# A change to a kernel

A Trainium2 kernel in raw Bass. Each change is traced through the code before it is run; then its result is given, and at the end why.

## The inputs

From the reference program:

~~~python
D_MODEL = 1024
BATCH = 1
SEQ = 128
DEPTH = 2
DEC_BATCH = 1
DEC_SEQ = 512
PAST_LEN = 128
GRID_W = 64
HEAD_DIM = 64
N_Q_HEADS = 8
N_KV_HEADS = 2
Q_PER_KV = N_Q_HEADS // N_KV_HEADS
ATTN_W = N_Q_HEADS * HEAD_DIM
KV_W = N_KV_HEADS * HEAD_DIM
WINDOW = 128
BLOCK = 128
ATTN_SCALE = 0.125
ROPE_THETA = 10000.0
NEG = -1e30
RWKV_HEADS = 4
RWKV_W = RWKV_HEADS * HEAD_DIM
DECAY_RANK = 64
ICLR_RANK = 64
GATE_RANK = 128
SHIFT_WIDTH = 3
DECAY_SCALE = 0.6065306597126334
GN_EPS = 64e-5
RWKV_IN_W = 3 * RWKV_W + GATE_RANK + 2 * DECAY_RANK + 2 * ICLR_RANK
RWKV_SPLITS = (RWKV_W, 2 * RWKV_W, 3 * RWKV_W, 3 * RWKV_W + GATE_RANK,
               3 * RWKV_W + GATE_RANK + 2 * DECAY_RANK)
FNET_GROUPS = 4
FNET_W = FNET_GROUPS * HEAD_DIM
MIX_W = ATTN_W + RWKV_W + FNET_W
IN_W = ATTN_W + 2 * KV_W + RWKV_IN_W + FNET_W
IN_SPLITS = (ATTN_W, ATTN_W + KV_W, ATTN_W + 2 * KV_W, ATTN_W + 2 * KV_W + RWKV_IN_W)
D_FF = -(-8 * D_MODEL // (3 * 256)) * 256
RMS_EPS = 1e-6
~~~

The reference program's inputs, by name, type and shape:

~~~text
x_prompt: float32 [1, 128, 1024]
x_sample: float32 [1, 512, 1024]
cache_k: float32 [1, 2, 128, 2, 64]
cache_v: float32 [1, 2, 128, 2, 64]
state_rwkv: float32 [1, 2, 2, 4, 64, 64]
c: float32 [1, 1024]
c_ctx: float32 [1024]
w_ada: float32 [2, 1024, 6144]
b_ada: float32 [2, 6144]
norm_mix_g: float32 [2, 1024]
norm_ffn_g: float32 [2, 1024]
w_in: float32 [2, 1024, 2176]
w_out: float32 [2, 1024, 1024]
attn_sink: float32 [2, 8]
rwkv_shift_w: float32 [2, 3, 1152]
rwkv_w0: float32 [2, 2, 256]
rwkv_w_up: float32 [2, 2, 64, 256]
rwkv_a0: float32 [2, 2, 256]
rwkv_a_up: float32 [2, 2, 64, 256]
rwkv_g_up: float32 [2, 128, 256]
rwkv_k_k: float32 [2, 256]
rwkv_k_a: float32 [2, 256]
rwkv_r_k: float32 [2, 4, 64]
rwkv_ln_g: float32 [2, 256]
rwkv_ln_b: float32 [2, 256]
ffn_w_in: float32 [2, 1024, 5632]
ffn_w_out: float32 [2, 2816, 1024]
norm_final_g: float32 [1024]
~~~

## The kernel

This version passes the check below. Parts that the changes do not touch are left out, as marked.

~~~python
import math
import numpy as np
import concourse.bass as bass
from concourse import mybir
from contextlib import ExitStack
D = 1024
NC_ = 128
NL = 512
T = NL + NC_
DEPTH = 2
KT = D // 128
DFF = 2816
# ... lines 13 to 97 left out
FIRST_SPLITS = (FFN0 + 1, FFN0, FFN0 + 2, FFN0 + 3)
SPLIT_AT = {u: FFN0 + FIRST_SPLITS.index(u) if u in FIRST_SPLITS else u for u in range(NUNIT)}
# ... lines 100 to 209 left out
def build(nc, I, O):
# ... lines 211 to 217 left out
    with ctx:
# ... lines 219 to 255 left out
        tables_ = sb("root_table", [128, 3])
        root_table, sigmoid_table, exp_table = (tables_[:, i:i + 1] for i in range(3))
# ... lines 258 to 260 left out
        eps = sb("eps", [128, 3])
# ... lines 262 to 449 left out
        mn_zero = sem("mn_zero")
# ... lines 451 to 668 left out
        def _(e):
            own = Own(e, pool_own)
            nc.gpsimd.memset(eps[:, 0:1], RMS_EPS).then_inc(mn_zero, 1)
            nc.gpsimd.memset(eps[:, 1:2], 1e-12).then_inc(mn_zero, 1)
            nc.gpsimd.memset(eps[:, 2:3], GN_EPS).then_inc(mn_zero, 1)
            nc.gpsimd.memset(ones[:, :], 1.0).then_inc(mn_zero, 1)
            nc.gpsimd.memset(csil[:, :, :], 0.0).then_inc(mn_zero, 1)
            params(e, 0)
            e.wait_ge(mn_zero, 5)
            e.wait_ge(xT_ps, 11)
            for l in range(DEPTH):
# ... lines 680 to 765 left out
                for u in FIRST_SPLITS:
                    weight_low(u)
                    if u == FIRST_SPLITS[0]:
# ... lines 769 to 778 left out
        def _(e):
# ... lines 780 to 804 left out
            for l in range(DEPTH):
# ... lines 806 to 847 left out
                def warm(n, bank=6):
                    for _ in range(n):
                        mm(ps[bank][:, 0:256], ident, mats[:, 0:2, :], start=True, stop=True)
# ... lines 851 to 877 left out
                def unit(u, order, total, first=0, by_halves=False):
                    name, ck, g, nk = UNITS[u]
                    if first == 0:
                        begin(name)
                        e.wait_ge(wl_ready.sem, wl_ready.upto(l, SPLIT_AT[u] + 1))
                    i, lat, cx = acc_item(name)
                    which = 0 if u < NPROJ else 1
                    hi, lo = ((in_hi, in_lo) if which == 0 else (h_hi, h_lo)) if name[0] != "f2" else (hid_hi, hid_lo)
                    if name[0] == "out":
                        hi, lo = row_hi, row_lo
                    w_hi, w_lo = unit_weights(l, u)[2:]
                    def operands(k, p):
                        v = (lo[:, ROW_LO[k], :] if lo is row_lo else lo[:, k, :]) if p == 2 else (
                            hi[k] if hi is row_hi else hi[:, k, :])
                        return (w_lo if p == 1 else w_hi)[:, k, :], v
                    if by_halves:
                        for n, (k, p) in enumerate(order):
                            w, v = operands(k, p)
                            last = mm(lat[:, 0:TH], w, v[:, 0:TH], start=(n == 0), stop=(n == total - 1))
                        last.then_inc(half_ps(), 1)
                        for n, (k, p) in enumerate(order):
                            w, v = operands(k, p)
                            last = mm(cx[:, 0:TH], w, v[:, TH:T], start=(n == 0), stop=(n == total - 1))
                        last.then_inc(acc_ready(), 1)
                        return last
                    for n, (k, p) in enumerate(order, first):
                        if u in (0, FFN0) and p == 0:
                            e.wait_ge(h_ready.sem, h_ready.upto(l, which * KT + k + 1))
                        if u in (0, FFN0) and p == 2:
                            e.wait_ge(hl_ready.sem, hl_ready.upto(l, which * KT + k + 1))
                        if name[:2] == ("f2", 0) and p == 0:
                            e.wait_ge(hid_split.sem, hid_split.upto(l, PARTS[name[2]][0] + k + 1))
                        if u == NPROJ and p == 0:
                            e.wait_ge(row_high.sem, row_high.upto(l, ROW_AT[k] + 1))
                        if u == NPROJ and p == 2:
                            e.wait_ge(row_low.sem, row_low.upto(l, ROW_AT[k] + 1))
                        w, v = operands(k, p)
                        mm(lat[:, 0:TH], w, v[:, 0:TH], start=(n == 0), stop=(n == total - 1))
                        last = mm(cx[:, 0:TH], w, v[:, TH:T], start=(n == 0), stop=(n == total - 1))
                    if first + len(order) == total:
                        last.then_inc(acc_ready(), 1)
                    return last
                def first_two(u):
                    n = 0
                    for k in (0, 1, 2, 3, -1, 4, -2, 5, -3, 6, 7):
                        step = [(k, 0), (k, 1)] if k >= 0 else [(-k - 1, 2)]
                        unit(u, step, 3 * KT, n)
                        unit(u + 1, step, 3 * KT, n)
                        n += len(step)
                    rest = [(k, 2) for k in range(3, KT)]
                    unit(u, rest, 3 * KT, n)
                    unit(u + 1, rest, 3 * KT, n)
                def whole(u, by_halves=False):
                    nk = UNITS[u][3]
                    unit(u, [(k, p) for k in range(nk) for p in range(3)], 3 * nk, by_halves=by_halves)
                def product(si, q):
                    n, w_hi, w_lo = fast_slot(si, q)
                    v_hi, v_lo, _ = fast_in(q)
                    bank = ps[5] if q in (A12, S1_, S4_) else ps[6 + si % 2]
                    e.wait_ge(bl_ready.sem, bl_ready.upto(l, 7 * si + q + 1))
                    if si == 0 and q in T_AT:
                        e.wait_ge(t_split.sem, t_split.upto(l, T_AT[q] + 1))
                    if q == A11 and si >= 2:
                        e.wait_ge(ps_taken.sem, ps_taken.upto(l, 4 * (si - 1)))
                    if q == A12 and si >= 1:
                        e.wait_ge(ps_taken.sem, ps_taken.upto(l, 4 * (si - 1) + 3))
                    if q in (S2_, S3_, S4_):
                        e.wait_ge(ps_copied.sem, ps_copied.upto(l, 3 * si + {S2_: 1, S3_: 2, S4_: 3}[q]))
                    if q in (S1_, A22):
                        e.wait_ge(ps_taken.sem, ps_taken.upto(l, 4 * si + {S1_: 1, A22: 2}[q]))
                    for k in range(4):
                        for p in range(3):
                            last = mm(bank[:, 0:TH], (w_lo if p == 1 else w_hi)[:, k, :],
                                      (v_lo if p == 2 else v_hi)[:, k, :],
                                      start=(q in (A11, A12, S1_) and k == 0 and p == 0),
                                      stop=(k == 3 and p == 2), skip_group_check=True)
                    last.then_inc(sp_done(), 1)
                def small():
                    e.wait_ge(ld_prow[l], 16 * 15)
                    lat, cx = begin(("small", 0))
                    tr(lat[:, 0:NPR], prow[:, :], ident[0:NPR, 0:NPR]).then_inc(acc_ready(), 1)
                if l == 0:
                    e.wait_ge(xT_sb[0], 5)
                    e.wait_ge(xT_sb[1], 5)
                    for k in range(2):
                        head_part(k)
                    small()
                    ada_rows(0, l)
                    for k in range(2, KT):
                        head_part(k)
                    ada_cols(0, l)
                    ada_rows(1, l)
                    ada_cols(1, l)
                    inverse(0)
                else:
                    small()
                def swap(r):
                    if r >= 2:
                        e.wait_ge(swap_read.sem, swap_read.upto(l, r - 1))
                    e.wait_ge(rot_raw.sem, rot_raw.upto(l, r + 1))
                    mm(ps[6 + r % 2][:, :], swapm, raw[:, r % 2, 0:NL], start=True, stop=True).then_inc(swap_ps(), 1)
                if l > 0:
                    warm(4)
                if l > 0:
                    inverse(0)
                if l > 0:
                    ada_rows(4, l)
                    first_two(0)
                else:
                    warm(4)
                    taken_in = [0, 0]
                    def head_units(tiles, passes):
                        for k in tiles:
# ... lines 991 to 997 stand in the diff
                    ada_cols(2, l)
                    head_units((0, 1), (2,))
                    ada_rows(3, l)
                    head_units((2, 3), (2,))
                    ada_cols(3, l)
                    head_units((4, 5), (0, 1))
                    head_units((4, 5), (2,))
                    head_units((6, 7), (0, 1))
                    head_units((6, 7), (2,))
                    ada_rows(4, l)
                for m in range(2, 9):
                    whole(UNIT_OF[("rw", m)])
                    if m % 2 == 0 and m < 8 - moved(l):
                        ada_cols(3 + m // 2, l)
                    if m % 2 == 1 and m < 7:
                        ada_rows(4 + m // 2, l)
                    if m == 7 and not moved(l):
                        ada_rows(7, l)
                if not moved(l):
                    ada_cols(7, l)
                def lora_rows(kind, t):
                    which, src = {"w": (0, 7), "a": (1, 8)}[kind]
                    for d in range(2):
                        lat, cx = begin((kind, t, d))
                        both(lat, cx, lora[64 * d:64 * d + 64, which, 128 * t:128 * t + 128], 0, 1,
                             ush[64 * d:64 * d + 64, src, :]).then_inc(acc_ready(), 1)
                whole(UNIT_OF[("q", 0)])
                whole(UNIT_OF[("q", 1)])
                swap(0)
                e.wait_ge(lora_in.sem, lora_in.upto(l, 1))
                lora_rows("w", 0)
                whole(UNIT_OF[("q", 2)])
                swap(1)
                whole(UNIT_OF[("q", 3)])
                swap(2)
                whole(UNIT_OF[("k", 0)])
                swap(3)
                whole(UNIT_OF[("v", 0)])
                swap(4)
                whole(UNIT_OF[("fn", 0)])
                e.wait_ge(kk_sq.sem, kk_sq.upto(l, 2))
                for t in range(2):
                    last = quarters(KK_SUM[t], ones64[:, 48:80], 0, 1, rate_sq[t])
                last.then_inc(kk_ps(), 1)
                e.wait_ge(swap_read.sem, swap_read.upto(l, 5))
                ada_rows(8 - moved(l), l)
                fn1 = [(k, 2) for k in range(KT)] + [(k, p) for k in range(KT) for p in range(2)]
                unit(UNIT_OF[("fn", 1)], fn1[:KT], 3 * KT).then_inc(lo_read(), 1)
                ada_cols(8 - moved(l), l)
                unit(UNIT_OF[("fn", 1)], fn1[KT:14], 3 * KT, KT)
                e.wait_ge(kk_inv.sem, kk_inv.upto(l, 2))
                for t in range(2):
                    spread(*KINV[t], rate_sq[t][:, 0:QW]).then_inc(kinv_ps(), 1)
                unit(UNIT_OF[("fn", 1)], fn1[14:20], 3 * KT, 14)
                e.wait_ge(kinv_taken.sem, kinv_taken.upto(l, 2))
                for d in range(2):
                    both(*KINV[d], lora[64 * d:64 * d + 64, 1, 0:128], 0, 1,
                         ush[64 * d:64 * d + 64, 8, :]).then_inc(a0_ps(), 1)
                unit(UNIT_OF[("fn", 1)], fn1[20:], 3 * KT, 20)
                lat, cx = begin(("kvT", 0))
                taken(e, l, ("v", 0))
                for t in range(4):
                    tr(lat[:, 128 * t:128 * t + 128], vraw[:, 128 * t:128 * t + 128], ident)
                tr(cx[:, 0:128], vraw[:, NL:T], ident)
                tr(cx[:, 128:256], kt[:, NL:T], ident)
                e.wait_ge(ld_par.sem, ld_par.upto(l, ld_par.per))
                tr(cx[:, 256:384], ckv[:, 0, :], ident).then_inc(acc_ready(), 1)
                e.wait_ge(a0_taken.sem, a0_taken.upto(l, 2))
                ada_rows(9 - moved(l), l)
                def ft1(t):
                    lat, cx = begin(("ft1", t))
                    for f in range(2):
                        out = lat[:, 256 * f:256 * f + 256]
                        if t < 2:
                            mm(out, uf[:, f, 1 + 128 * t:129 + 128 * t], chan_table[:, 0:256], start=True, stop=False)
                            last = mm(out, turned_in[:, f, 128 * t:128 * t + 128], chan_table[:, 256:512],
                                      start=False, stop=True)
                        else:
                            mm(out, uf[:, f, NL:T], chan_table[:, 0:256], start=True, stop=True)
                            last = mm(cx[:, f:f + 1], chan_table[:, 0:128], uf[:, f, 0:1], start=True, stop=True)
# ... lines 1078 to 1219 left out
                def recurrence(first, last_group, items_before, pairs_before):
# ... lines 1221 to 1235 left out
                    for g in range(first, last_group):
# ... lines 1237 to 1392 left out
                        order = y_order(group)
                        for i, (p, ht, d, t, hf, ck) in enumerate(chain_steps(group)):
                            n = [q[0] for q in group].index(p)
                            if i in factors_at(g):
                                quads(factors_at(g)[i])
                            e.wait_ge(qmn_sb.sem, qmn_sb.upto(l, base + n + 1))
                            slot, need = PLAN[(ht, g, d, ck)]
                            if need is None and g == CTX_GROUP:
                                e.wait_ge(ctx_zero.sem, ctx_zero.upto(l, 1))
                            elif need is None:
                                e.wait_ge(s0_sb.sem, s0_sb.upto(l, 2 * ht + d + 1))
                            else:
                                e.wait_ge(st_sb.sem, st_sb.upto(l, need))
                            if needs_state(ck, d):
                                for o in rows_of:
                                    last = mm(ps[2 * p + 1 - hf][o, 256:320], MN[o, p, 0, hf, :], St[ht][o, d, slot, :],
                                              start=False, stop=True, skip_group_check=True)
                                last.then_inc(st_ps(), 1)
                                nchain[0] += 1
                            for o in rows_of:
                                last = mm(ps[2 * p + hf][o, 192:256], St[ht][o, d, slot, :], Qt[p][o, hf, :],
                                          start=False, stop=True, skip_group_check=True)
                            seen[p] = seen.get(p, 0) + 1
                            if seen[p] == 2:
                                last.then_inc(y_ps(), 1)
                            if g in (0, 3) and i in (4, 5):
                                n = i - 4
                                assert GROUPS[g + 1][n][0] == order[n][0]
                                e.wait_ge(y_sb.sem, y_sb.upto(l, base + n + 1))
                                token_tiles(g + 1, n)
                            if g in (0, 3) and i in (6, 7):
                                products(g + 1, i - 6)
                                ahead_ = 2
                            if g == len(GROUPS) - 1 and i in (6, 7):
                                e.wait_ge(y_sb.sem, y_sb.upto(l, base + 2))
                                unit(NPROJ, early[2 * (i - 6):2 * (i - 5)], 3 * KT, 2 * (i - 6))
                    e.wait_ge(st_sb.sem, st_sb.upto(l, nchain[0]))
                    e.wait_ge(y_sb.sem, y_sb.upto(l, len(GROUPS[0]) * last_group))
                recurrence(0, CTX_GROUP, ITEM_AT[("out", 0)], NATT_A)
                attention(NATT_A, NATT, ITEM_AT[("out", 0)], 0, CTX_GROUP)
                recurrence(CTX_GROUP, len(GROUPS), ITEM_AT[("out", 0)], NATT)
                ahead = l + 1 if l + 1 < DEPTH else None
                def post_begin(name):
                    i, lat, cx = post_item(name)
                    if i >= 2:
                        e.wait_ge(post_free[i % 2].sem, post_free[i % 2].upto(l, i // 2))
                    return lat, cx
                for t in range(2):
                    lat, cx = post_begin(("mean", t))
                    both(lat, cx, mean64, 0, 1, ush[:, 2 + t, :]).then_inc(post_ready(), 1)
                unit(NPROJ, early[in_chain:n0], 3 * KT, in_chain)
                for t in range(2):
                    lat, cx = post_begin(("var", t))
                    e.wait_ge(ysq_ready.sem, ysq_ready.upto(l, t + 1))
                    quarters(lat, mean64[:, 48:80], 0, 1, e01[:, t, :]).then_inc(post_ready(), 1)
                unit(NPROJ, early[n0:], 3 * KT, n0)
                unit(NPROJ + 1, early[:n1], 3 * KT)
                for t in range(2):
                    lat, cx = post_begin(("vinv", t))
                    e.wait_ge(var_inv.sem, var_inv.upto(l, t + 1))
                    spread(lat, cx, e01[:, t, 0:QW]).then_inc(post_ready(), 1)
                for a, b, t in ((n1, n2, 0), (n2, n3, 1), (n3, len(early), None)):
                    unit(NPROJ + 1, early[a:b], 3 * KT, a)
                    if t is not None:
                        lat, cx = post_begin(("g", t))
                        both(lat, cx, lora[:, 2, 128 * t:128 * t + 128], 0, 1, ush[:, 6, :]).then_inc(post_ready(), 1)
                post_taken(e, l, ("g", 0))
                post_taken(e, l, ("g", 1))
                if ahead:
                    ada_rows(0, ahead)
                unit(NPROJ, late, 3 * KT, len(early))
                unit(NPROJ + 1, late, 3 * KT, len(early))
                for m in range(2, KT):
                    unit(NPROJ + m, early + late, 3 * KT, by_halves=(m == KT - 1))
                    if ahead and m == 3:
                        ada_cols(0, ahead)
                        ada_rows(1, ahead)
                    if ahead and m == 5:
                        ada_cols(1, ahead)
                        ada_rows(2, ahead)
# ... lines 1473 to 1481 stand in the diff
                else:
                    warm(3)
                inverse(1)
                if ahead:
                    warm(4, 3)
                else:
                    ada_rows(11, l)
                first_two(FFN0)
                if ahead:
                    ada_cols(3, ahead)
                else:
                    ada_cols(11, l)
                for u in range(FFN0 + 2, FFN0 + 2 * NPLAIN):
                    whole(u)
                for part in range(len(PARTS)):
                    for si in fast_pairs(part):
                        for q in range(7):
                            product(si, q)
                    for m in range(KT):
                        whole(UNIT_OF[("f2", m, part)], m == KT - 1 and part == len(PARTS) - 1)
                        if part == len(PARTS) - 1 and m > 0:
                            if not ahead:
# ... lines 1504 to 1510 stand in the diff
            e.wait_ge(root_done.sem, root_done.upto(DEPTH, 1))
            mm(ps[5][:, 256:260], rot[:, 0:128], mats[:, 5:9, 0], start=True, stop=True)
            mm(ps[5][:, 260:261], rot[:, 128:256], mats[:, 5, 0:1], start=True, stop=True).then_inc(rcol_ps, 1)
        @block.scalar
        def _(e):
# ... lines 1516 to 1521 stand in the diff
                    ACT.Copy).then_inc(xT_sb[0], 1)
            e.wait_ge(mn_zero, 5)
            def norm_square(l, which, k):
                if k >= 2:
                    e.wait_ge(sq_added.sem, sq_added.upto(l if which else l - 1, (0 if which else KT - 2) + k - 1))
                act(sq[:, 0 if k else 1, :], x[:, k, :], ACT.Square).then_inc(sq_ready() if l < DEPTH else sq_ready.sem, 1)
            def last_square(l, which, la, name):
                e.wait_ge(sq_added.sem, sq_added.upto(la, (0 if which else KT - 2) + KT - 2))
                e.wait_ge(half_x.sem, half_x.upto(la, 1 if which else 2))
                act(sq[:, 0, 0:TH], x[:, KT - 1, 0:TH], ACT.Square)
                taken(e, la, name)
                act(sq[:, 0, TH:T], x[:, KT - 1, TH:T], ACT.Square).then_inc(sq_ready() if l < DEPTH else sq_ready.sem, 1)
            def load_root_table():
                act(root_table[:, :], eps[:, 0:1], ACT.Sqrt)
            def norm_root(l, which):
                e.wait_ge(nsum_ready.sem, nsum_ready.upto(l, which + 1))
                act(rot[:, 0:QW], ps[5][:, 0:QW], ACT.Sqrt, bias=eps[:, 0:1]).then_inc(
                    root_done(), 1)
            def norm_affine(l, which, k, dst):
                e.wait_ge(h_scaled.sem, h_scaled.upto(l, which * KT + k + 1))
                for s, (a, b) in enumerate(STREAMS):
                    last = act(dst[:, k, a:b], h[:, k, a:b], ACT.Identity, bias=mod[:, 24 * which + k, s:s + 1],
                               scale=gain[:, which, k, s:s + 1])
                return last
            def head_high():
                def rounded(k):
                    e.wait_ge(head_full, k + 1 - sum(d <= k for d in HEAD_DIRECT))
                    act(in_hi[:, k, :], h[:, k, :], ACT.Copy).then_inc(h_ready(), 1)
                for p in range(KT // 2):
                    e.wait_ge(gain_ready.sem, gain_ready.upto(0, p + 1))
                    for k in (2 * p, 2 * p + 1):
                        if k in HEAD_DIRECT:
                            norm_affine(0, 0, k, in_hi).then_inc(h_ready(), 1)
                        else:
                            norm_affine(0, 0, k, h).then_inc(head_full, 1)
                    for k in (2 * p, 2 * p + 1):
                        if k not in HEAD_DIRECT:
                            rounded(k)
            def norm_high(l, which):
                dst = h_hi if which else in_hi
                def rounded(k):
                    e.wait_ge(h_full.sem, h_full.upto(l, which * (KT - DIRECT) + k - DIRECT + 1))
                    act(dst[:, k, :], h[:, k, :], ACT.Copy).then_inc(h_ready(), 1)
                for k in range(DIRECT):
                    norm_affine(l, which, k, dst).then_inc(h_ready(), 1)
                for k in range(DIRECT, KT):
                    norm_affine(l, which, k, h).then_inc(h_full(), 1)
                    if k > DIRECT:
                        rounded(k - 1)
                rounded(KT - 1)
            for q_ in range(2):
                e.wait_ge(xT_sb[q_], 5)
            for l in range(DEPTH):
                def ready(name):
                    i, lat, cx = acc_item(name)
                    e.wait_ge(acc_ready.sem, acc_ready.upto(l, i + 1))
                    return acc_free[i % 2], lat, cx
                layer_before(e, l)
                if l == 0:
                    for k in range(0, KT, 2):
                        if k >= 2:
                            e.wait_ge(sq_used, k - 1)
                        act(sq[:, 0, :], x[:, k, :], ACT.Square).then_inc(sq_first[0], 1)
                norm_root(l, 0)
                if l > 0:
                    free, lat, cx = ready(("small", 0))
                    act(par[:, :], lat[:, 0:NPR], ACT.Copy).then_inc(free(), 1)
                    taken(e, l, ("small", 0))
                    act(omka[:, :], par[:, PR_KA:PR_KA + 2], ACT.Copy, scale=-1.0, bias=1.0).then_inc(par_ready(), 1)
                def weight_high(u, of=None):
                    name = UNITS[u][0]
                    if name[0] == "f2":
                        _, m, part = name
                        if m == 0:
                            e.wait_ge(bl_ready.sem, bl_ready.upto(l, 7 * fast_pairs(part)[-1] + S4_ + 1))
                        elif m < 3:
                            e.wait_ge(sp_done.sem, sp_done.upto(l, 7 * (fast_pairs(part)[-1] + 1)))
                        else:
                            e.wait_ge(acc_ready.sem, acc_ready.upto(l, ITEM_AT[("f2", m - 3, part)] + 1))
                    elif u in FIRST_SPLITS:
                        k = KT - 3 if u == FFN0 + 1 else KT - 1 if u == FFN0 + 3 else KT - 2
                        e.wait_ge(acc_ready.sem, acc_ready.upto(l, ITEM_AT[("out", k)] + 1))
                    elif u == 2 and of is None:
                        e.wait_ge(wl_ready.sem, wl_ready.upto(l, 2))
                    elif u == 3 and of is None:
                        e.wait_ge(ada_done.sem, ada_done.upto(l, 6))
                    elif u >= 2 and u != NPROJ + 2 and of is None:
                        e.wait_ge(acc_ready.sem, acc_ready.upto(l, ITEM_AT[UNITS[u - 2][0]] + 1))
                    key, raw_w, hi, lo = unit_weights(l if of is None else of, u)
                    landed(e, key)
                    act(hi, raw_w, ACT.Copy).then_inc(wh_ready(), 1)
                if l == 0:
                    weight_high(0)
                    weight_high(1)
                if l == 0:
                    head_high()
                    weight_high(2)
                    weight_high(3)
# ... lines 1620 to 1626 left out
                for m in range(9):
                    if m >= 2:
                        weight_high(m + 2)
# ... lines 1630 to 1654 left out
                for r, name in enumerate((("q", 0), ("q", 1), ("q", 2), ("q", 3), ("k", 0))):
                    weight_high(UNIT_OF[name] + 2)
# ... lines 1657 to 1672 left out
                weight_high(UNIT_OF[("v", 0)] + 2)
# ... lines 1674 to 1690 left out
                for t in range(2):
                    act(rate_sq[t][:, 0:QW], KK_SUM[t], ACT.Sqrt, bias=eps[:, 1:2]).then_inc(kk_root(), 1)
# ... lines 1693 to 1724 left out
                act(sigmoid_table[:, :], eps[:, 0:1], ACT.Sigmoid)
# ... lines 1726 to 1736 left out
                act(exp_table[:, :], eps[:, 0:1], ACT.Exp)
# ... lines 1738 to 1774 left out
                def recurrence(first, last_group):
                    for g in range(first, last_group):
# ... lines 1777 to 1782 left out
                                ACT.Copy).then_inc(fin_sb(), 1)
                        def tokens(n):
                            p = group[n][0]
                            e.wait_ge(tok_ps.sem, tok_ps.upto(l, base + n + 1))
                            act(TOK[p].rearrange("p (b a) t -> p b (a t)", b=2), PS[:, 2 * p:2 * p + 2, 256:512],
                                ACT.Copy).then_inc(tok_sb(), 1)
                        if g in (0, CTX_GROUP):
                            tokens(0)
                            tokens(1)
                        if g == 0:
                            prep_exp(1, 0)
                        if g == CTX_GROUP:
                            load_root_table()
                            e.wait_ge(o_sb.sem, o_sb.upto(l, NATT))
                        for d in range(2) if g in (0, 3) else ():
                            ht = group[0][1]
                            e.wait_ge(s0_ps.sem, s0_ps.upto(l, 2 * ht + 2))
                            ck = 0 if d == 0 else LCH - 1
                            act(St[ht][:, d, 0, :], ps[7][:, 64 * d:64 * d + 64], ACT.Copy,
                                scale=emid[:, ht, d, ck:ck + 1]).then_inc(s0_sb(), 1)
                        def left_copy(rnd, n):
                            p = group[n][0]
                            e.wait_ge(left_ps.sem, left_ps.upto(l, 6 * base + (rnd - 1) * ng + n + 1))
                            if rnd > 1:
                                e.wait_ge(right_sb.sem, right_sb.upto(l, 5 * base + (rnd - 2) * ng + n + 1))
                            got = ps[2 * p][:, 0:384].rearrange("p (h s) -> p h s", h=2)
                            if rnd == 1:
                                act(SQUARES[p], PS[:, 2 * p:2 * p + 2, 0:128], ACT.Copy).then_inc(left_sb(), 1)
                            elif rnd <= 3:
                                act((None, W_, W1)[rnd - 1][p], ps[2 * p][:, 0:128].rearrange("p (h t) -> p h t", h=2),
                                    ACT.Copy).then_inc(left_sb(), 1)
                            elif rnd <= 5:
                                act(NV[p], got, ACT.Copy).then_inc(left_sb(), 1)
                            else:
                                act(VV[p], got[:, :, 0:128], ACT.Copy).then_inc(left_sb(), 1)
                        for n in range(2 if g in (0, CTX_GROUP) else 0, ng):
                            tokens(n)
                        if g == 3:
                            row_split(ROW_EARLY[0])
                            row_split(ROW_EARLY[1])
                        if g == 4:
                            e.wait_ge(ft_done.sem, ft_done.upto(l, 2))
                            row_split(ROW_EARLY[4])
                            row_split(ROW_EARLY[5])
                        for rnd in range(1, 7):
                            for n in range(ng):
                                left_copy(rnd, n)
                        for n, (p, ht, d, t) in enumerate(group):
                            e.wait_ge(ug_ps.sem, ug_ps.upto(l, base + n + 1))
                            act(UG[p].rearrange("p h a t -> p (h a t)"), ps[2 * p][:, 0:256],
                                ACT.Copy).then_inc(ug_sb(), 1)
                        if g == 0:
                            prep_exp(1, 1)
                        if g == 3:
                            row_split(ROW_EARLY[2])
                            row_split(ROW_EARLY[3])
                            weight_high(NPROJ)
                recurrence(0, CTX_GROUP)
                attention(NATT_A, NATT)
                recurrence(CTX_GROUP, len(GROUPS))
                e.wait_ge(y_ps.sem, y_ps.upto(l, NPAIR))
                weight_high(NPROJ + 1)
                weight_high(NPROJ + 2)
                for t in range(2):
                    post_taken(e, l, ("mean", t))
                    act(e01[:, t, :], ush[:, 2 + t, :], ACT.Square).then_inc(ysq_ready(), 1)
                for t in range(2):
                    i, lat, cx = post_item(("var", t))
                    e.wait_ge(post_ready.sem, post_ready.upto(l, i + 1))
                    act(e01[:, t, 0:QW], lat[:, 0:QW], ACT.Sqrt, bias=eps[:, 2:3]).then_inc(post_free[i % 2](), 1)
                ahead = l + 1 if l + 1 < DEPTH else None
                for t in range(2):
                    post_taken(e, l, ("g", t))
                    row_split(4 + t)
                if ahead:
                    ada_rows(0, ahead)
                for k in range(KT):
                    if 0 < k and k + 2 < KT:
                        weight_high(NPROJ + k + 2)
                    elif k == KT - 2:
# ... lines 1863 to 1873 stand in the diff
                e.wait_ge(fin_st.sem, fin_st.upto(l, 128))
                norm_root(l, 1)
                act(root_table[:, :], eps[:, 0:1], ACT.Silu)
                if ahead:
                    ada_rows(3, ahead)
                e.wait_ge(kv_stored.sem, kv_stored.upto(l, 32))
                norm_high(l, 1)
                if not ahead:
                    ada_rows(11, l)
                def gate_silu(i):
                    i_, lat, cx = acc_item(("gate", i))
                    e.wait_ge(acc_ready.sem, acc_ready.upto(l, i_ + 1))
                    if i > 0:
                        e.wait_ge(hid_split.sem, hid_split.upto(l, i))
                    act(tmp[:, 0:TH], lat[:, 0:TH], ACT.Silu)
                    act(tmp[:, TH:T], cx[:, 0:TH], ACT.Silu).then_inc(hid_sig(), 1)
                def sum_high(q):
                    hi, lo, full = fast_in(q)
                    e.wait_ge(acc_ready.sem, acc_ready.upto(l, ITEM_AT[("up", 0)] + 1))
                    e.wait_ge(t_sum.sem, t_sum.upto(l, 4))
                    act(hi, full, ACT.Copy).then_inc(t_high(), 1)
                def block_high(si, q):
                    n, hi, lo = fast_slot(si, q)
                    part = part_of(si)
                    if n >= 5:
                        e.wait_ge(sp_done.sem, sp_done.upto(l, 7 * si + q - 4))
                    elif part == 0 and n > 0:
                        e.wait_ge(acc_ready.sem, acc_ready.upto(l, ITEM_AT[("gate" if n < 3 else "up", 1)] + 1))
                    elif part > 0 and n < 2:
                        e.wait_ge(sp_done.sem, sp_done.upto(l, 7 * si))
                    elif part > 0:
                        e.wait_ge(acc_ready.sem, acc_ready.upto(l, ITEM_AT[("f2", 5 if n == 2 else 7, part - 1)] + 1))
                    n_ring, raw_b = fast_raw(l, si, q)
                    if n_ring is None:
                        e.wait_ge(s_sum.sem, s_sum.upto(l, 4 * si + {S1_: 1, S2_: 2, S3_: 3, S4_: 4}[q]))
                    else:
                        e.wait_ge(w_ready[n_ring % SLOTS], READY[n_ring])
                    act(hi, raw_b, ACT.Copy).then_inc(bh_ready(), 1)
                def block_ahead(si, q, step):
                    n = 7 * si + q + step
                    if n // 7 in fast_pairs(part_of(si)):
                        block_high(n // 7, n % 7)
                def product_copy(si, q, out, bank):
                    e.wait_ge(sp_done.sem, sp_done.upto(l, 7 * si + q + 1))
                    act(out, bank[:, 0:TH], ACT.Copy).then_inc(ps_copied(), 1)
                def pair_high(si, tile):
                    e.wait_ge(ps_taken.sem, ps_taken.upto(l, 4 * si + 4))
                    act(hid_hi[:, tile, 0:TH], E1[si % 2], ACT.Copy)
                    e.wait_ge(right_ready.sem, right_ready.upto(l, si + 1))
                    act(hid_hi[:, tile, TH:T], E2, ACT.Copy).then_inc(hid_high(), 1)
                def left_or_right_silu(si, n, v):
                    e.wait_ge(ps_taken.sem, ps_taken.upto(l, 4 * si + n))
                    if si == 0:
                        e.wait_ge(hid_split.sem, hid_split.upto(l, NPLAIN))
                    act(v, v, ACT.Silu).then_inc(g_sig(), 1)
                gate_silu(0)
                block_high(0, 0)
                sum_high(S2_)
                sum_high(S1_)
                gate_silu(1)
                block_high(0, 1)
                block_high(0, 2)
                sum_high(S3_)
                sum_high(A22)
                block_high(0, 3)
                for part in range(len(PARTS)):
                    f2 = UNIT_OF[("f2", 0, part)]
                    final = part == len(PARTS) - 1
                    for si in fast_pairs(part):
                        ends = si == fast_pairs(part)[-1]
                        own_x, tile = ps[6 + si % 2], si + NPLAIN - PARTS[part][0]
                        if si >= 2:
                            e.wait_ge(hid_split.sem, hid_split.upto(l, si + 1))
                        product_copy(si, A11, E1[si % 2], own_x)
                        if si > fast_pairs(part)[0]:
                            pair_high(si - 1, tile - 1)
                        if si == 0:
                            block_high(0, 4)
                        block_ahead(si, A11, 5)
                        block_ahead(si, A12, 5)
# ... lines 1954 to 1959 left out
                        if ends:
                            weight_high(f2)
# ... lines 1962 to 1966 left out
                    weight_high(f2 + 1)
                    if final:
                        load_root_table()
                    for m in range(KT):
                        if m + 2 < KT:
                            weight_high(f2 + m + 2)
                        elif final and ahead and m == KT - 2:
                            weight_high(0, ahead)
# ... lines 1975 to 1979 left out
                        if final and ahead and m >= KT - 2:
                            for u in (1, 2) if m == KT - 2 else (3,):
                                weight_high(u, ahead)
# ... lines 1983 to 1986 left out
            act(rot[:, 0:256], ps[5][:, 0:256], ACT.Sqrt, bias=eps[:, 0:1]).then_inc(root_done.sem, 1)
# ... lines 1988 to 1992 left out
        def _(e):
# ... lines 1994 to 2000 left out
            e.wait_ge(mn_zero, 5)
# ... lines 2002 to 2657 left out
    arrays, I, O = {}, {}, {}
# ... lines 2659 to 2661 left out
        I[name] = nc.dram_tensor("in_" + name, a.shape, f32, kind="ExternalInput").ap()
# ... lines 2663 to 2667 left out
~~~

## The check

Each version is built for the chip and then run in the instruction-level simulator with its race detector on. The run must end, and the outputs must be finite and agree with the reference within bounds. A version can fail by a data race, a semaphore race, a deadlock, NaN or inf, wrong values, a read of memory that it has not written, or a refusal by the build. The simulator fills memory that was never written with NaN and refuses most reads of bytes that still belong to an earlier tile.

## Change 1, to the kernel above

~~~diff
--- before.py
+++ after.py
@@ -991,7 +991,9 @@
                             for u in range(2):
                                 unit(u, [(k, p) for p in passes], 3 * KT, taken_in[u])
                                 taken_in[u] += len(passes)
-                    head_units((0, 1), (0, 1))
+                    for u, p in ((0, 0), (1, 0), (0, 1), (1, 1)):
+                        unit(u, [(0, p), (1, p)], 3 * KT, taken_in[u])
+                        taken_in[u] += 2
                     ada_rows(2, l)
                     head_units((2, 3), (0, 1))
                     e.wait_ge(h_scaled.sem, h_scaled.upto(l, KT))
@@ -1473,9 +1475,9 @@
                 sum_first(1)
                 if ahead:
                     ada_cols(2, ahead)
+                    warm(1)
+                else:
                     warm(2)
-                else:
-                    warm(4)
                 sum_last(1)
                 if ahead:
                     ada_rows(3, ahead)
@@ -1504,7 +1506,7 @@
                                 last_part(m - 1)
                 if ahead:
                     sum_first(0)
-                    warm(4)
+                    warm(2)
                     sum_last(0)
                 else:
                     last_part(KT - 1)
@@ -1516,6 +1518,7 @@
             act = nc.scalar.activation
             e.wait_ge(c_ready, 1)
             act(csil_s[:, :], cvec[:, 0:16], ACT.Sigmoid).then_inc(c_ready, 1)
+            act(root_table[:, :], eps[:, 0:1], ACT.Sqrt)
             for t in range(5):
                 e.wait_ge(xT_ps, 2 * t + 2)
                 act(x[:, 0:4, 128 * t:128 * t + 128], ps[4][:, :].rearrange("p (k t) -> p k t", k=4),
@@ -1863,11 +1866,12 @@
                         weight_high(FIRST_SPLITS[0])
                     if k == KT - 1:
                         last_square(l, 1, l, ("out", k))
+                        weight_high(FIRST_SPLITS[-1])
                     else:
                         taken(e, l, ("out", k))
                         norm_square(l, 1, k)
                     if k == KT - 2:
-                        for u in FIRST_SPLITS[1:]:
+                        for u in FIRST_SPLITS[1:-1]:
                             weight_high(u)
                     if ahead and k in (3, 5):
                         ada_rows(k // 2, ahead)
~~~

### Trace

1. Hunks in diff order.
   - PE, layer 0: `head_units((0, 1), (0, 1))` becomes four calls of `unit(u, [(0, p), (1, p)], ...)`, touching accumulators of units 0 and 1, `taken_in`, `h_ready` and `wl_ready`.
   - PE: `warm(2)`/`warm(4)` become `warm(1)`/`warm(2)` before `sum_last(1)`; bank 6.
   - PE: `warm(4)` becomes `warm(2)` before `sum_last(0)`; bank 6.
   - ACT, start: new `act(root_table[:, :], eps[:, 0:1], ACT.Sqrt)` after the sigmoid of `cvec`, before the `xT_ps` loop.
   - ACT: `weight_high(FFN0 + 3)` moves from k = 6 to k = 7, after `last_square`; `wh_ready`, `acc_ready`.

2. Head units, counts. Before, each unit received (0,0),(0,1),(1,0),(1,1) in two calls. Now u=0 gets (0,0),(1,0) at first=0, then u=1 the same at first=0, then (0,1),(1,1) at first=2 for each. `taken_in` ends at [4, 4] either way, and `total` is 24. The following tiles (2,3) start at n=4. The final tiles (6,7) with pass 2 reach 24, so `acc_ready` still increments once per unit.

3. Does the new order break accumulation or a wait? `start=(n == 0)` falls on the first matmul of each accumulator, so nothing already summed is cleared. `begin(name)` still runs for unit 0 and then unit 1, with the same `wl_ready` targets as before. The p == 0 steps wait `h_ready` for k+1 = 1, then 2. The p == 1 steps come later on the same queue with the same `hi` tiles, so that readiness covers them. ACT's `head_high` does not wait on these units in the printed lines, and both initial `weight_high` calls precede it. No new cycle is visible.

4. Warm counts. `warm` issues matmuls of `ident` and `mats[:, 0:2, :]` into `ps[bank][:, 0:256]` with start and stop and no increment. Layer 0 issues 1 in place of 2; layer 1 issues 2 in place of 4; the tail of layer 0 issues 2 in place of 4. No semaphore count depends on them, and no wait is removed. Fewer writes of the same kind to bank 6 add no access.

5. Moved weight. `FIRST_SPLITS` is (FFN0+1, FFN0, FFN0+2, FFN0+3). At k = 6 the loop over `[1:-1]` now does FFN0 and FFN0+2; at k = 7 FFN0+3 follows. The `wh_ready` sequence keeps its order. Its wait is `ITEM_AT[("out", 7)] + 1`, and `last_square` already waits through `taken` on that same item. PE produces out 7 without FFN0+3's high part: `unit(NPROJ + m, ...)` uses projection weights. Can Pool block `last_square`? `weight_low` for FFN0+3 is last in its list and its body is left out; `last_square` needs `sq_added` and `half_x`, neither shown coming from that split. No cycle follows from printed lines.

6. New Sqrt: operands. `root_table` is column 0 of `tables_`, [128, 1]; `eps[:, 0:1]` is [128, 1] in SBUF, and the same form exists as `load_root_table`. It is legal. Who writes `eps[:, 0:1]`? Pool: `nc.gpsimd.memset(eps[:, 0:1], RMS_EPS).then_inc(mn_zero, 1)`, the first of five increments.

7. What orders that memset before the new read? ACT has passed only `e.wait_ge(c_ready, 1)`. Its `e.wait_ge(mn_zero, 5)` stands after the five-trip loop, hence after the new instruction. The `xT_ps` waits also come after it.

8. Could `c_ready` carry Pool's memset? Pool's printed opening is five memsets, `params(e, 0)`, then `e.wait_ge(mn_zero, 5)`; no printed Pool line there increments `c_ready`. The producer of `cvec` is left out; an indirect order would need it to be ordered after Pool's memset first. Nothing printed supplies one. Engines run their own streams and synchronise only through semaphores, as the Trainium skill's architecture overview states, so Pool merely starting early is no order.

9. Does it surface as NaN? The memset is Pool's first instruction and `cvec` must arrive first for ACT, so the bytes are probably written in time. The result goes to `root_table`, a dummy used for table loading. Values would stay right; the fault is the unordered write/read pair on `eps` column 0.

10. Weighing. The reordered head matmuls, the warm counts and the moved split close. The remaining fault is at kernel start and independent of schedule: ACT reads `eps[:, 0:1]` before waiting on `mn_zero`. The race detector is expected to report a data race there. An uninitialised read is the less likely form, and a hidden order through `c_ready` is the main way to a pass.

Verdict before the run: it fails with a data race (chance of passing: 12 in 100).

### Result

The version failed with a data race.

~~~text
RaceCondition: Single-core race (core 0)
READ(eps) without proper synchronization with prior op WRITE(eps) which is Pool instruction #5, but this READ is only synchronized with Pool instructions through #4.
Prior Instruction I-495 :  PL Memset out=[dt.float32@eps_set:[[3, 128], [1, 1]]] mode=Const constant=897988541  update:S[mn_zero]++1
Current Instruction I-17435 : ACT Activation out=[dt.float32@root_table_set:[[3, 128], [1, 1]]] in=[dt.float32@eps_set:[[3, 128], [1, 1]], 0, 1, 0] func=ActivationFunctionType.Sqrt 
~~~

## Trying a fix

Steps 7 and 10 found this fault. Pool instruction #5 (I-495) is the `eps[:, 0:1]` memset with `S[mn_zero]++1`; I-17435 is the added Sqrt on ACT, synchronised with Pool only through #4. ACT needs its `mn_zero` wait before that read.

~~~diff
--- before.py
+++ after.py
@@ -1519,4 +1519,5 @@
             e.wait_ge(c_ready, 1)
             act(csil_s[:, :], cvec[:, 0:16], ACT.Sigmoid).then_inc(c_ready, 1)
+            e.wait_ge(mn_zero, 5)
             act(root_table[:, :], eps[:, 0:1], ACT.Sqrt)
             for t in range(5):
~~~

The wait for all five memsets puts the write of `eps` column 0 before the Sqrt, and five is the full count printed for `mn_zero`, so no uncounted increment is in sight. Pool issues those memsets ahead of any printed wait, so a deadlock is unlikely. The later wait becomes redundant. The remaining risk is a fault that the early stop hid, most likely around the moved `weight_high(FIRST_SPLITS[-1])`, whose Pool counterpart is partly left out. Chance of passing: 88 in 100.

The patched version passed the check.

The pass confirms that the `eps` race is gone and that the changed program runs to right values in the simulator; the patched version was not run on a chip. The patch cures the fault and keeps every line of the change. The Sqrt and the copies after it now also wait for four memsets that the Sqrt does not read. The later `e.wait_ge(mn_zero, 5)` on ACT could be dropped. No hunk was tested alone.

## Why change 1 failed

The rule that decides the case is in the Trainium skill's architecture overview: engines run separate streams and order each other only through semaphores. Before the change, the printed ACT reads of `eps` all stood behind ACT's `e.wait_ge(mn_zero, 5)`.

On a chip the read would be equally unordered, so stale bytes are possible (not run). The printed lines only write `root_table` and never read it, so a wrong result there would probably be discarded, but many lines are left out. Whether any output could suffer is not settled.

The trace in hindsight. Steps 6 to 8 decided it: the writer, the late wait, and no printed order through `c_ready`.

Step 9 is false in "The memset is Pool's first instruction": the message numbers it #5, and it is first only in the Pool block. Its "probably written in time" was a guess; the race stands either way.

The doubt in step 8, a hidden order through the producer of `cvec`, is settled: the order reaches Pool #4 only.

Step 5 rested on the left-out bodies of `taken` and the Pool split code. The pass of the patched version, which keeps the other changes, supports steps 2 to 5 in the simulator.

To carry over. When an instruction is hoisted or added near the start of an engine's stream, even a dummy one that only loads a table, find the writer of each operand and check that the write is ordered before the new line: for example by a wait on that writer's semaphore that stands before it, not a few lines later, or by an earlier wait on another engine or DMA that was itself ordered after the write.
